# A change to a kernel

A Trainium2 kernel in raw Bass for eight cores. Each change is traced through the code before it is run; then its result is given, and at the end why.

## The inputs

From the reference program:

~~~python
D_MODEL = 1024
BATCH = 32
SEQ = 2048
DEPTH = 1
HEAD_DIM = 64
ROPE_THETA = 10000.0
BAND_BLOCK = 128
A_Q_HEADS = 8
A_KV_HEADS = 2
A_REP = A_Q_HEADS // A_KV_HEADS
A_WINDOW = 128
B_Q_HEADS = 8
B_KV_HEADS = 2
B_REP = B_Q_HEADS // B_KV_HEADS
CMP_BLOCK = 32
CMP_STRIDE = 16
CMP_HIDDEN = 256
SLC_BLOCK = 64
SLC_TOP_N = 16
B_WINDOW = 512
FFN_HIDDEN = ((-(-8 * D_MODEL // 3) + 255) // 256) * 256
ALPHA = (2 * DEPTH) ** 0.25
BETA = (8 * DEPTH) ** -0.25
LN_EPS = 1e-5
NEG = -1e30
BIG = 1e9
A_Q = A_Q_HEADS * HEAD_DIM
A_KV = A_KV_HEADS * HEAD_DIM
B_Q = B_Q_HEADS * HEAD_DIM
B_KV = B_KV_HEADS * HEAD_DIM
N_NSA_GATES = 3 * B_Q_HEADS
SPLIT_SIZES = (A_Q, A_KV, A_KV, B_Q, B_KV, B_KV, B_KV, B_KV, B_KV, B_KV, N_NSA_GATES, 2 * D_MODEL)
D_IN = A_Q + 2 * A_KV + B_Q + 6 * B_KV + N_NSA_GATES + 2 * D_MODEL
kernel_name = "hybrid_swa_sink_nsa_gated_deepnorm"
def setup_inputs(seed: int = 0) -> dict:
    key = jax.random.key(seed)
    ks = jax.random.split(key, 24)
    L = DEPTH
    def nrm(k, shape, scale):
        return jax.random.normal(k, shape, jnp.float32) * scale
    fan_c = CMP_BLOCK * HEAD_DIM
    return {
        "x": nrm(ks[0], (BATCH, SEQ, D_MODEL), 1.0),
        "w_in": nrm(ks[1], (L, D_MODEL, D_IN), D_MODEL ** -0.5),
        "sinks": nrm(ks[2], (L, A_Q_HEADS), 0.5),
        "cmp_pe_k": nrm(ks[3], (L, CMP_BLOCK, HEAD_DIM), 0.1),
        "cmp_w1_k": nrm(ks[4], (L, fan_c, CMP_HIDDEN), fan_c ** -0.5),
        "cmp_b1_k": nrm(ks[5], (L, CMP_HIDDEN), 0.01),
        "cmp_w2_k": nrm(ks[6], (L, CMP_HIDDEN, HEAD_DIM), CMP_HIDDEN ** -0.5),
        "cmp_pe_v": nrm(ks[7], (L, CMP_BLOCK, HEAD_DIM), 0.1),
        "cmp_w1_v": nrm(ks[8], (L, fan_c, CMP_HIDDEN), fan_c ** -0.5),
        "cmp_b1_v": nrm(ks[9], (L, CMP_HIDDEN), 0.01),
        "cmp_w2_v": nrm(ks[10], (L, CMP_HIDDEN, HEAD_DIM), CMP_HIDDEN ** -0.5),
        "w_proj_a": nrm(ks[11], (L, A_Q, D_MODEL), A_Q ** -0.5),
        "w_proj_b": nrm(ks[12], (L, B_Q, D_MODEL), B_Q ** -0.5),
        "w_out": nrm(ks[13], (L, D_MODEL, D_MODEL), BETA * D_MODEL ** -0.5),
        "ln1_g": 1.0 + nrm(ks[14], (L, D_MODEL), 0.01),
        "ln1_b": nrm(ks[15], (L, D_MODEL), 0.01),
        "w_gate": nrm(ks[16], (L, D_MODEL, FFN_HIDDEN), D_MODEL ** -0.5),
        "w_up": nrm(ks[17], (L, D_MODEL, FFN_HIDDEN), D_MODEL ** -0.5),
        "w_down": nrm(ks[18], (L, FFN_HIDDEN, D_MODEL), BETA * FFN_HIDDEN ** -0.5),
        "ln2_g": 1.0 + nrm(ks[19], (L, D_MODEL), 0.01),
        "ln2_b": nrm(ks[20], (L, D_MODEL), 0.01),
    }
~~~

## The kernel

This version passes the check below. Parts that the changes do not touch are left out, as marked.

~~~python
import numpy as np
from contextlib import ExitStack
import concourse.bass as bass
import concourse.mybir as mybir
from concourse.bass_utils import run_bass_kernel_spmd
F32 = mybir.dt.float32
BF16 = mybir.dt.bfloat16
AF = mybir.ActivationFunctionType
ALU = mybir.AluOpType
D = 1024
S = 2048
NT = 16
DH = 64
# ... lines 14 to 27 left out
def host_consts():
# ... lines 29 to 56 left out
    half = DH // 2
# ... lines 58 to 61 left out
    rope = np.stack([np.concatenate([cos] * 4, axis=0), np.concatenate([sin] * 4, axis=0)], axis=1)
# ... lines 63 to 79 left out
def host_weights(inp):
# ... lines 81 to 85 left out
    def first(name, idx):
# ... lines 87 to 96 left out
    for nm in ("qa", "qn"):
# ... lines 98 to 117 left out
    for kv in ("k", "v"):
        w1 = np.asarray(inp["cmp_w1_" + kv][0], np.float32)
# ... lines 120 to 127 left out
    for nm in ("ln1_g", "ln1_b", "ln2_g", "ln2_b"):
        out[nm] = np.ascontiguousarray(np.broadcast_to(np.asarray(inp[nm][0], np.float32)[None, :], (128, D)))
    return out
W_KC, W_VC, W_K1, W_KW, W_QA, W_QB, W_GM, W_P, W_G, W_U = 0, 1, 2, 4, 5, 9, 13, 29, 37, 59
# ... lines 132 to 175 left out
        self.handle = handle
# ... lines 177 to 179 left out
    def mark(self, *key, by=1):
        self.n += by
        self.marks[key] = self.n
        return by
    def at(self, *key):
        if self.known is None:
            return 0
        return self.known[key]
# ... lines 188 to 191 left out
    def wait_ge(self, sem, value):
        if value > self.passed.get(id(sem), 0):
            self.q.wait_ge(sem.handle, value)
            self.passed[id(sem)] = value
# ... lines 196 to 222 left out
    def __init__(self, d, item, part, parts, dur, after, place=None, block=None, ring=(6, 7)):
        self.d, self.ring = d, ring
        self.item, self.part, self.parts, self.dur = item, part, parts, dur
        self.open = set(after)
        self.place, self.block = place, block
        self.fresh, self.last_head = [], False
class Plan:
    RINGS = {"z": 2, "t": 3, "o": 4, "row": 3}
    LAG = {"pe": 0.25, "act": 0.15, "dve": 0.12, "pool": 0.12}
    def __init__(self):
        self.pe = []
        self.table = {"act": [], "dve": [], "pool": [], "sp": []}
        self.bank = {}
        self.before = {}
        self.user = [None] * 8
        self.first = [None] * 8
        self.count = {r: 0 for r in self.RINGS}
        self.t_user = []
        self.row_user = []
        self.rset, self.set_of, self.o_of, self.z_of = [], {}, {}, {}
        self.w_block = []
# ... lines 244 to 250 stand in the diff
            for g in range(2):
                self.units += block_units(c, g)
                self.bounds.append((len(self.units) + 1) // 2)
        self.pairs = [self.units[i:i + 2] for i in range(0, len(self.units), 2)]
        self.pair_of = {u: i // 2 for i, u in enumerate(self.units)}
# ... lines 256 to 258 left out
        self.block, self.d, self.ring = None, 0, (6, 7)
        self.done, self.ended = {}, {}
# ... lines 261 to 263 left out
    def task(self, eng, step, key, dur, after, rank=3, lag=None):
        self.tasks[eng].append(Task(self.d, step, key, dur, rank, self.LAG.get(eng, 0.0) if lag is None else lag, after))
# ... lines 266 to 269 left out
    def dense(self, item, dur, after=(), parts=1):
        for i in range(parts):
            self.lane["D"].append(Piece(self.d, item, i, parts, dur / parts, list(after) + [("w",) + w for w in self.blocks_of(item)]
                                        if i == 0 else (), "any", self.block, self.ring))
    def blocks_of(self, item):
        return [(j,) for j in self.w_of.get(item, [])]
    def turn(self, item, dur, after):
        self.turns.append(Piece(0, item, 0, 1, dur, after, "any"))
# ... lines 278 to 285 stand in the diff
            self.done["w", j] = 0.0
        self.w_last.append(items[-1])
        for it in items:
            self.w_of.setdefault(it, []).append(j)
    def t_slot(self, user):
        tj = self.take("t")
        self.t_user.append(user)
        if tj < 3:
            return tj, []
        b = self.t_user[tj - 3]
        return tj, [b + (1,) if b[0] == "act" else b]
    def kv(self, kv, tc):
        it = ("kv", kv, tc)
        self.dense(it, 1.75)
        self.task("act", ("kcl", kv, tc), ("kcl", kv, tc), 1.5, [("pe", it)] + ([("kcl", kv, tc - 1)] if tc else []), 1)
    def query_score(self, kinds, g, tc):
# ... lines 302 to 316 stand in the diff
        n = len(self.rset)
        self.rset.append((kind, k, tc))
        self.set_of[kind, k, tc] = n
        a, b = ("r", n, 0), ("r", n, 1)
        self.dense(a, 1.75, (), 2)
# ... lines 322 to 328 stand in the diff
            for h in range(2):
                zi = self.take("z")
                self.z_of[n, h] = zi
# ... lines 332 to 340 stand in the diff
        self.task("act", ("v", tt), ("v", tt), 0.75, [("pe", it)], 2)
    def comp(self, kv, hc):
        it = ("c1", kv, hc)
        self.dense(it, 1.75, [("kcl", kv, 3), ("w1", kv)])
        self.task("dve", ("cb", kv, hc), ("cb", kv, hc), 0.1, [("pe", it)], 0)
        room = [("h1", 0, hc)] if kv else []
# ... lines 347 to 358 left out
    def merge(self, c, fc):
# ... lines 360 to 362 left out
        tj, room = self.t_slot(("y", c, fc))
# ... lines 364 to 372 left out
        self.task("pool", ("y", c, fc, tj), ("y", c, fc), 1.3, [("tm", c, fc, 1)] + ([("pe", ("c2", 4 * c - 1, 1))] if c else []), 1)
    def row(self, what, tt):
        ri = self.take("row")
        self.row_user.append((what, tt))
    def row_load(self, ri):
        what, tt = self.row_user[ri]
# ... lines 379 to 384 stand in the diff
            after.append(("hst", tt))
        self.task("sp", (what, tt, ri), (what, tt) if not 24 <= ri < 27 else ("later", tt), 0.1, after, 2, 4.0)
        if 24 <= ri < 27:
            self.done[what, tt] = 0.0
        self.d = 0
    def norm(self, ln, tt, ri):
# ... lines 391 to 399 left out
    def c2(self, tt):
        ri = self.row_user.index(("xrow", tt))
# ... lines 402 to 410 left out
        it = ("htr", tt)
        self.turn(it, 0.5, [("hbf", tt)] + ([("pe", ("htr", tt - 1))] if tt else []))
        self.task("act", ("hT", tt), ("hT", tt), 1.02, [("pe", it)] + ([("hT", tt - 1)] if tt else []), 1)
    def channel(self, p, hc):
        for i in range(2):
            self.use((W_G, W_U)[i] + hc, [("gu", p, hc, tc, i) for tc in range(2)])
        tj, room = self.t_slot(("act", p, hc))
# ... lines 418 to 424 left out
    def down(self, tt):
        ri = self.row_user.index(("hrow", tt))
# ... lines 427 to 438 left out
    def attention(self):
        runs = 0
        for i, pair in enumerate(self.pairs):
            after, dur, pdur, pafter = set(), 0.0, 0.0, [("exp", i)]
# ... lines 443 to 446 left out
            for u in pair:
                kind, g, qt, kt = u
                n = self.set_of["q", {"a": g}.get(kind, 2 + g), qt // 4]
                first = {"a": max(0, qt - 1), "c": 0, "s": 0, "w": max(0, qt - 3)}[kind]
# ... lines 451 to 483 left out
    def stage(self, k, g, qt):
        kind = "a" if k == "stA" else "s"
        b = self.order_b(g, qt, 2)
        after = [("pe", ("S", self.pair_of[kind, b[0], b[1], b[1]]))] if b else []
# ... lines 488 to 493 left out
    def compressed(self, g, qt):
        b = self.order_b(g, qt, 2)
        pair = self.pair_of["c", g, qt, 0]
        after = [("pe", ("P", pair))] + ([("acc", "s") + b] if b else [])
# ... lines 498 to 523 left out
    def out_turn(self, a, g, qt, mark):
        it = ("otr", a, g, qt)
        c = qt // 4
        after = [mark]
# ... lines 528 to 533 left out
    def make(self):
# ... lines 535 to 539 left out
        for ri in range(32):
            self.row_load(ri)
        self.overlap()
        down = ("pe", ("dn", 8, 1))
        self.task("dve", ("start",), ("start",), 1.0, [("pe", ("c1", 1, 1))], 0)
        for kv in range(2):
# ... lines 546 to 552 stand in the diff
        self.prologue()
        self.ring = (6, 7)
        self.lane["D"][-1].last_head = True
        for c in range(4):
            for g in range(2):
                self.block = 2 * c + g
# ... lines 559 to 585 left out
        self.block, self.ring = 8, range(8)
# ... lines 587 to 597 left out
        for n, (kind, k, tc) in enumerate(self.rset):
# ... lines 599 to 618 left out
        self.block, self.d, self.ring = -2, -1, (0, 1, 2, 3)
# ... lines 620 to 626 left out
        for kv in range(2):
            self.use((W_KC, W_VC)[kv], [("kv", kv, tc) for tc in range(4)])
        for half in range(2):
# ... lines 630 to 640 left out
        for kv in range(2):
# ... lines 642 to 646 left out
        self.comp_out()
    def release(self, item):
        k = item[0]
# ... lines 650 to 656 stand in the diff
            return ("gx",) + item[1:]
        if k == "g":
            return ("tg",) + item[1:]
        if k == "p":
            return ("tm",) + item[1:]
        if k in ("c2", "dn"):
            return ("pre", 1 if k == "c2" else 2) + item[1:]
        if k == "htr":
            return ("hT",) + item[1:]
        if k in ("otr", "aug"):
            return ("tr", item)
        if k == "S":
            return ("exp", item[1])
        if k == "gu":
            return ("act" if item[4] else "silu",) + item[1:4]
        if item[1] == "a":
            return ("da",) + item[2:]
        if item[1] == "c":
# ... lines 675 to 681 stand in the diff
            self.first[b] = (d, item)
            self.before.setdefault(item, [])
        else:
            self.before.setdefault(item, []).append((self.user[b][0] - d, self.user[b][1]))
        self.user[b] = (d, item)
# ... lines 687 to 700 left out
    def choose(self, t):
        ended = ("pe", ("P", len(self.pairs) - 1)) in self.done
# ... lines 703 to 730 left out
        if p.block in (-2, -1, 8):
            return False
        at = self.now()
# ... lines 734 to 815 left out
    def push(self, eng, t, *step, d=0):
        self.table[eng].append((t, d, step))
    def finish_tables(self):
# ... lines 819 to 823 left out
        ended = self.ended
        for j in range(n):
            if j < 6:
                t, d = ended[self.w_last[j - 6]], 1
                self.push("sp", t + 0.1, "w", j, d=1)
# ... lines 829 to 842 stand in the diff
        t = ended["c2", 15, 1]
        self.push("sp", t, "wd")
# ... lines 845 to 852 stand in the diff
                if t >= T:
                    t, d = t - T, d - 1
# ... lines 855 to 859 left out
class Program:
    SEMS = [
        "p_dense", "p_score", "p_pv",
        "a_const", "a_z", "a_kc", "a_v", "a_gx", "a_gs", "a_kcmp", "a_exp", "a_tg", "a_hbf", "a_hT", "a_silu",
        "v_const", "v_step", "v_start", "v_cb", "v_gel", "v_h1", "v_t", "v_cva", "v_stage", "v_otok", "v_acc", "v_tmp",
# ... lines 865 to 871 stand in the diff
    def __init__(self, nseq, known):
        self.nseq = nseq
# ... lines 874 to 876 left out
        self.dr = {}
        for nm, shp in CONST_SPECS + WEIGHT_SPECS:
            self.dr[nm] = nc.dram_tensor(nm, list(shp), F32, kind="ExternalInput").ap()
        self.dr["x"] = nc.dram_tensor("x", [nseq, S, D], F32, kind="ExternalInput").ap()
        self.dr["xt"] = nc.dram_tensor("xt", [nseq, D, S], F32, kind="ExternalInput").ap()
        self.dr["out"] = nc.dram_tensor("out", [nseq, S, D], F32, kind="ExternalOutput").ap()
        for nm, shp in (("wblk", [N_BLK, 128, 8, 128]), ("wv", [128, 8, 408]), ("wout", [128, 8, D]), ("wd", [128, NHC, D]),
                        ("w1k", [128, 16, 256]), ("w1v", [128, 16, 256])):
            self.dr[nm + "_b"] = nc.dram_tensor(nm + "_b", shp, BF16, kind="Internal").ap()
        self.dr["h"] = nc.dram_tensor("h_rows", [nseq, S, D], F32, kind="Internal").ap()
        self.plan = Plan()
        self.begun = set()
        self.n_w = len(self.plan.w_block)
    def counts(self):
        return {name: sem.marks for name, sem in self.sems.items()}
    def at(self, name, off, shape, dt):
        return self.nc.alloc_sbuf_tensor_at(name, list(shape), dt, offset=self.base + off)
    def build(self):
        nc = self.nc
        with ExitStack() as es:
            E = es.enter_context
            self.ident = E(nc.sbuf_tensor("sb_ident", [128, 128], BF16))
            self.sel_bias = E(nc.sbuf_tensor("sb_sel_bias", [128, 8, 32], F32))
            self.cva = [E(nc.sbuf_tensor("sb_cva%d" % i, [128, 97], BF16)) for i in range(2)]
            self.w2k = E(nc.sbuf_tensor("sb_w2k", [128, 2, 64], BF16))
            self.w2v = E(nc.sbuf_tensor("sb_w2v", [128, 2, 64], BF16))
# ... lines 903 to 905 left out
            self.pet = E(nc.sbuf_tensor("sb_pet", [128, 2, 16], BF16))
# ... lines 907 to 910 left out
            self.pair = [E(nc.psum_tensor("bpair%d" % i, [128, 1024], F32)) for i in range(4)]
# ... lines 912 to 915 left out
            self.sems = {}
            for nm in names:
                self.sems[nm] = Sem(E(nc.semaphore(nm)), None if self.known is None else self.known[nm])
# ... lines 919 to 926 left out
        at = self.at
        self.xT = at("xT", M_XT, [128, 8, S], BF16)
        self.QB = [at("QB%d" % g, M_QB + 4096 * g, [128, 4, 512], BF16) for g in range(2)]
        self.Qn = [at("Qn%d" % g, M_QN + 4096 * g, [128, 4, 512], BF16) for g in range(2)]
        self.QA = [at("QA%d" % g, M_QA + 4096 * g, [128, 4, 512], BF16) for g in range(2)]
        self.kcmpV = at("kcmpV", M_KCMP, [128, 2, 16, 128], BF16)
        self.stA = [at("stA%d" % i, M_STA + 1024 * i, [128, 4, 128], BF16) for i in range(2)]
        self.stB = [at("stB%d" % i, M_STB + 3072 * i, [128, 12, 128], BF16) for i in range(2)]
# ... lines 935 to 939 left out
        self.zq = [at("zq%d" % i, M_ZQ + 1024 * i, [128, 512], BF16) for i in range(2)]
        self.ro = [at("ro%d" % i, M_O + 1024 * i, [128, 512], BF16) for i in range(4)]
        self.rope = [at("rope%d" % i, (M_ROPE0, M_ROPE1)[i], [128, 2, 512], F32) for i in range(2)]
# ... lines 943 to 949 left out
        self.wv = at("wv", M_OT + 8192, [128, 8, 408], BF16)
# ... lines 951 to 961 left out
        self.w1 = [at("w1k", M_PT - 16384, [128, 16, 256], BF16), at("w1v", M_PT - 8192, [128, 16, 256], BF16)]
# ... lines 963 to 965 left out
        for sq in range(-1, self.nseq + 1):
# ... lines 967 to 974 left out
    def tslot(self, sq, tj):
        return self.tt[self.slot(sq, tj, len(self.plan.t_user), 3)]
    def wait_t_free(self, eng, sq, tj):
        s = self.sems
        b = self.back(sq, tj, len(self.plan.t_user), 3)
        if b is None:
            return
        user = self.plan.t_user[b[1]]
        if user[0] == "ro":
            eng.wait_ge(s["g_ro"], s["g_ro"].at(b[0], user[1], user[2]))
        elif user[0] == "y":
            eng.wait_ge(s["g_y"], s["g_y"].at(b[0], user[1], user[2]))
        else:
            eng.wait_ge(s["v_act"], s["v_act"].at(b[0], user[1], user[2], 1))
    def pe_bank_free(self, pe, sq, item):
        s = self.sems
        for d, it in self.plan.before[item]:
            q = sq + d
            if not 0 <= q < self.nseq:
                continue
            k = it[0]
# ... lines 996 to 1002 stand in the diff
                pe.wait_ge(s["a_gx"], s["a_gx"].at(q, it[1], it[2]))
            elif k == "kcmp":
                pe.wait_ge(s["a_kcmp"], s["a_kcmp"].at(q))
            elif k == "cva":
# ... lines 1007 to 1035 left out
    def pool_constants(self, pool):
        s, g, dr = self.sems, self.nc.gpsimd, self.dr
        for c in range(4):
            if c < 3:
# ... lines 1040 to 1057 stand in the diff
        self.begun.add((sq, j, "pool"))
        self.wait_block_free(pool, sq, j)
        d = s["d_wc%d" % (j % 6)]
        self.nc.gpsimd.dma_start(out=self.wr[j % 6][:], in_=self.dr["wblk"][self.plan.w_block[j]]).then_inc(
            d.handle, d.mark(sq, j, by=16))
    def wait_block_free(self, eng, sq, j):
        s = self.sems
        b = self.back(sq, j, self.n_w, 6)
# ... lines 1066 to 1072 stand in the diff
        s = self.sems
        if (sq, c, "x") in self.begun:
            return
        self.begun.add((sq, c, "x"))
        if sq > 0:
            pool.wait_ge(s["p_dense"], s["p_dense"].at(sq - 1, ("gu", c // 2, NHC - 1, 1, 1)))
        src = self.dr["xt"][sq].rearrange("(k p) t -> p k t", p=128)
        d = s["d_xT%d" % c]
        self.nc.gpsimd.dma_start(out=self.xT[:, :, c * 512:(c + 1) * 512], in_=src[:, :, c * 512:(c + 1) * 512]).then_inc(
# ... lines 1082 to 1084 left out
    def pool_step(self, pool, sq, step):
        dr, s, g = self.dr, self.sems, self.nc.gpsimd
# ... lines 1087 to 1091 left out
        elif k == "w1":
            if sq == 0:
                for kv in range(2):
                    d = s["d_cast_w1" + "kv"[kv]]
                    g.dma_start(out=self.w1[kv][:], in_=dr["w1" + "kv"[kv]]).then_inc(d.handle, d.mark(sq, by=16))
        elif k == "wv":
            if sq == 0:
                g.dma_start(out=self.wv[:], in_=dr["wv"]).then_inc(s["d_cast_wv"].handle, s["d_cast_wv"].mark(sq, by=16))
        elif k == "eblk":
            if sq > 0:
                pool.wait_ge(s["p_dense"], s["p_dense"].at(sq - 1, self.last_down(sq - 1)))
            for i in range(2):
                g.dma_start(out=self.Ksl[64:96, i, :], in_=dr["eblk"]).then_inc(s["d_eblk"].handle, s["d_eblk"].mark(sq, by=16))
        elif k == "wout":
            if sq == 0:
                pool.wait_ge(s["p_dense"], s["p_dense"].at(sq, ("c1", 1, 1)))
                g.dma_start(out=self.Wout[:], in_=dr["wout"]).then_inc(
                    s["d_cast_wout"].handle, s["d_cast_wout"].mark(sq, by=16))
# ... lines 1110 to 1117 stand in the diff
                self.wait_down_region(pool, sq)
                g.dma_start(out=self.Wd[:, 2 * i:2 * i + 2, :], in_=dr["wd"][:, 2 * i:2 * i + 2, :]).then_inc(
                    s["d_cast_wd"].handle, s["d_cast_wd"].mark(sq, i, by=16))
        elif k == "ro":
# ... lines 1122 to 1124 left out
        elif k == "y":
            c, fc, tj = step[1:]
            t = self.tslot(sq, tj)
            pool.wait_ge(s["v_tm"], s["v_tm"].at(sq, c, fc, 1))
            if c > 0:
                pool.wait_ge(s["p_dense"], s["p_dense"].at(sq, ("c2", 4 * c - 1, 1)))
# ... lines 1131 to 1141 left out
    def wait_down_region(self, eng, sq):
        s = self.sems
        eng.wait_ge(s["p_dense"], s["p_dense"].at(sq, ("c2", NT - 1, 1)))
        if sq == 0:
            eng.wait_ge(s["d_store"], s["d_store"].at("wout"))
        for x in self.plan.rope_last[3]:
            eng.wait_ge(s["v_t"], s["v_t"].at(sq, *x))
    def stats(self, ln, tt):
        return self.lnst[:, 32 * (tt % 3):32 * (tt % 3) + 32]
    def pool_rotate(self, pool, sq, n, h, tj, oi):
# ... lines 1152 to 1158 stand in the diff
            pool.wait_ge(d, d.at(*b))
        if self.plan.rset[n][0] == "kw":
            pool.wait_ge(s["g_step"], s["g_step"].n)
# ... lines 1162 to 1171 left out
    def pool_branch(self, pool, sq, gr, qt, kind):
        s, g = self.sems, self.nc.gpsimd
# ... lines 1174 to 1182 left out
        if b is not None:
            pool.wait_ge(s["p_dense"], s["p_dense"].at(b[0], ("otr", "b", b[1], b[2])))
# ... lines 1185 to 1192 left out
    def sp_program(self):
        dr, s, q = self.dr, self.sems, self.nc.sync
        sp = Engine(q)
        for dst, src in ((self.sel_bias[:], "sel_bias"), (self.b1[:, 0:2], "b1k"), (self.b1[:, 2:4], "b1v"),
                         (self.esink[:], "sinks")):
            q.dma_start(out=dst, in_=dr[src]).then_inc(s["d_const_sp"].handle, s["d_const_sp"].mark("all", by=16))
        self.walk(sp, self.sp_step, self.plan.table["sp"])
# ... lines 1200 to 1206 stand in the diff
    def sp_step(self, sp, sq, step):
        dr, s, q = self.dr, self.sems, self.nc.sync
# ... lines 1209 to 1219 stand in the diff
        elif k == "ws":
            if sq == 0:
                j = step[1]
                d = s["d_ws%d" % (j % 6)]
                sp.wait_ge(s["d_wc%d" % (j % 6)], s["d_wc%d" % (j % 6)].at(sq, j))
                q.dma_start(out=dr["wblk_b"][self.plan.w_block[j]], in_=self.wr[j % 6][:]).then_inc(
# ... lines 1226 to 1229 left out
        elif k == "w1":
            kv = step[1]
            if sq > 0:
                sp.wait_ge(s["p_dense"], s["p_dense"].at(sq - 1, ("dn", 10, 1)))
                sp.wait_ge(s["d_keep_w1" + "kv"[kv]], s["d_keep_w1" + "kv"[kv]].at())
                d = s["d_w1" + "kv"[kv]]
                q.dma_start(out=self.w1[kv][:], in_=dr["w1%s_b" % "kv"[kv]]).then_inc(d.handle, d.mark(sq, by=16))
        elif k == "wv":
            if sq > 0:
                sp.wait_ge(s["p_dense"], s["p_dense"].at(sq - 1, self.last_down(sq - 1)))
                sp.wait_ge(s["d_keep_wv"], s["d_keep_wv"].at())
                q.dma_start(out=self.wv[:], in_=dr["wv_b"]).then_inc(s["d_wv"].handle, s["d_wv"].mark(sq, by=16))
        elif k == "wout":
            if sq > 0:
                sp.wait_ge(s["p_dense"], s["p_dense"].at(sq, ("c1", 1, 1)))
                sp.wait_ge(s["d_store"], s["d_store"].at("wout"))
                q.dma_start(out=self.Wout[:], in_=dr["wout_b"]).then_inc(s["d_wout"].handle, s["d_wout"].mark(sq, by=16))
        elif k == "wsout":
            if sq == 0:
                sp.wait_ge(s["d_cast_wout"], s["d_cast_wout"].at(sq))
                q.dma_start(out=dr["wout_b"], in_=self.Wout[:]).then_inc(s["d_store"].handle, s["d_store"].mark("wout", by=16))
        elif k == "wd":
            if sq > 0:
                self.wait_down_region(sp, sq)
                sp.wait_ge(s["d_store"], s["d_store"].at("wd"))
                for i in range(2):
                    q.dma_start(out=self.Wd[:, 11 * i:11 * i + 11, :], in_=dr["wd_b"][:, 11 * i:11 * i + 11, :]).then_inc(
                        s["d_wd"].handle, s["d_wd"].mark(sq, 10 * i, by=16))
        elif k == "wsd":
            if sq == 0:
                i = step[1]
                if i == 10:
                    sp.wait_ge(s["d_cast_wd"], s["d_cast_wd"].at(sq, i))
                    q.dma_start(out=dr["wd_b"], in_=self.Wd[:]).then_inc(s["d_store"].handle, s["d_store"].mark("wd", by=16))
# ... lines 1264 to 1276 left out
        elif k in ("xrow", "hrow"):
            tt, ri = step[1:]
            i = self.slot(sq, ri, 32, 3)
            b = self.back(sq, ri, 32, 3)
            if b is not None:
                what, t0 = self.plan.row_user[b[1]]
# ... lines 1283 to 1287 left out
            src = dr["x"]
            if k == "hrow":
                src = dr["h"]
# ... lines 1291 to 1293 left out
        else:
            tt, ri = step[1:]
            ln, what, dst = (1, "xrow", dr["h"]) if k == "hst" else (2, "hrow", dr["out"])
# ... lines 1297 to 1320 left out
    def sp_plain_queries(self, sp, sq, n, h, zi):
        s, q = self.sems, self.nc.sync
        kind, k, tc = self.plan.rset[n]
# ... lines 1324 to 1326 left out
        for j in range(4):
            q.dma_start(out=self.Qn[k - 2][32 * h:32 * h + 32, j, :], in_=z[32 * j:32 * j + 32, :]).then_inc(
                d.handle, d.mark(sq, zi, by=16))
        d.marks[(sq, "q", n, h)] = d.n
    def sp_rotated(self, sp, sq, n, h, oi):
        s, q = self.sems, self.nc.sync
        kind, k, tc = self.plan.rset[n]
# ... lines 1334 to 1336 left out
        if kind == "k1":
            for g in range(2):
                for dst, src in ((self.Kwa[64 + 32 * h:96 + 32 * h, g, ts_], o[32 * g:32 * g + 32, :]),
                                 (self.Ksl[32 * h:32 * h + 32, g, ts_], o[64 + 32 * g:96 + 32 * g, :])):
                    q.dma_start(out=dst, in_=src).then_inc(d.handle, d.mark(sq, oi, by=16))
        elif kind == "kw":
            for hf in range(2):
                for g in range(2):
                    q.dma_start(out=self.Kwa[32 * hf:32 * hf + 32, g, ts_], in_=o[64 * hf + 32 * g:64 * hf + 32 * g + 32, :]
                                ).then_inc(d.handle, d.mark(sq, oi, by=16))
        elif k < 2:
            self.wait_queries_read(sp, sq, "a", k, tc)
            for j in range(4):
                q.dma_start(out=self.QA[k][64 + 32 * h:96 + 32 * h, j, :], in_=o[32 * j:32 * j + 32, :]).then_inc(
                    d.handle, d.mark(sq, oi, by=16))
        else:
            self.wait_queries_read(sp, sq, "sw", k - 2, tc)
            for j in range(4):
                q.dma_start(out=self.QB[k - 2][32 * h:32 * h + 32, j, :], in_=o[32 * j:32 * j + 32, :]).then_inc(
# ... lines 1356 to 1361 left out
        item, part, parts = step
# ... lines 1363 to 1368 left out
    def pe_item(self, pe, sq, it, part, parts):
        s, t = self.sems, self.nc.tensor
# ... lines 1371 to 1373 left out
        n0, n1 = 8 * part // parts, 8 * (part + 1) // parts
        bank = self.bank[self.plan.bank[it]]
# ... lines 1376 to 1382 stand in the diff
            tc = it[2] if k == "kv" else it[1] if k == "g" else 2 * it[1] + it[3] if k == "gu" else self.plan.rset[it[1]][2]
            if k == "gu":
# ... lines 1385 to 1451 left out
        if part == parts - 1:
            i.then_inc(s["p_dense"].handle, s["p_dense"].mark(sq, it))
# ... lines 1454 to 1456 left out
    def pe_compress(self, pe, sq, kv, hc, bank):
        s, t = self.sems, self.nc.tensor
        d = s[("d_cast_w1" if sq == 0 else "d_w1") + "kv"[kv]]
        pe.wait_ge(d, d.at(sq))
        if sq == 0:
            pe.wait_ge(s["d_const_pool"], s["d_const_pool"].at("all"))
# ... lines 1463 to 1470 left out
    def pe_wait_keys(self, eng, sq, kind, kt):
        s = self.sems
        n = self.plan.set_of["kw" if kind == "w" else "k1", 0, kt // 4]
        for h in range(1 if kind == "w" else 2):
            d = s["d_o%d" % (self.plan.o_of[n, h] % 4)]
            eng.wait_ge(d, d.at(sq, "set", n, h))
# ... lines 1477 to 1482 stand in the diff
            q0 = qt % 4 * 128
            k = {"a": g, "c": 2 + g, "s": 2 + g, "w": 2 + g}[kind]
# ... lines 1485 to 1521 left out
        i.then_inc(s["p_score"].handle, s["p_score"].mark(sq, i_))
    def pe_values(self, pe, sq, i_):
        s, t = self.sems, self.nc.tensor
        pe.wait_ge(s["a_exp"], s["a_exp"].at(sq, i_))
# ... lines 1526 to 1530 left out
        for j, (kind, g, qt, kt) in enumerate(self.plan.pairs[i_]):
            first = {"a": max(0, qt - 1), "c": 0, "s": 0, "w": max(0, qt - 3)}[kind]
# ... lines 1533 to 1555 left out
    def act_step(self, act, sq, step):
# ... lines 1557 to 1609 left out
        elif k == "tg":
            c, fc, i, tj = step[1:]
# ... lines 1612 to 1615 left out
        elif k == "hbf":
            tt, ri, hi = step[1:]
# ... lines 1618 to 1629 left out
        else:
            p, hc, tc, tj = step[1:]
# ... lines 1632 to 1635 left out
    def act_compression_input(self, act, sq, kv, tc):
        s, a = self.sems, self.nc.scalar
        act.wait_ge(s["p_dense"], s["p_dense"].at(sq, ("kv", kv, tc)))
        src = self.bank[self.plan.bank["kv", kv, tc]].rearrange("p (b m q) -> p q m b", b=32, m=8, q=2)
# ... lines 1640 to 1657 left out
    def dve_run(self, dve, sq, step):
# ... lines 1659 to 1673 left out
                v.tensor_tensor(out=self.cbias[:, j:j + 1], in0=self.bank[self.plan.bank["c1", kv, hc]][:, 256:257],
                                in1=self.b1[:, j:j + 1], op=ALU.add).then_inc(s["v_cb"].handle, s["v_cb"].mark(kv, hc))
# ... lines 1676 to 1693 left out
            v.tensor_scalar(out=self.cva[g][0:127, 0:64], in0=self.bank[self.plan.bank["cva", g]][0:127, 0:64], scalar1=0.5,
                            scalar2=None, op0=ALU.mult).then_inc(s["v_cva"].handle, s["v_cva"].mark(sq, g))
        elif k in ("stA", "stB"):
# ... lines 1697 to 1707 left out
        elif k == "tm":
            c, fc, i, tj = step[1:]
            t = self.tslot(sq, tj)[:, i, :]
            dve.wait_ge(s["a_tg"], s["a_tg"].at(sq, c, fc, i))
            dve.wait_ge(s["p_dense"], s["p_dense"].at(sq, ("p", c, fc, i)))
            v.scalar_tensor_tensor(out=t, in0=t, scalar=1.0, in1=self.bank[self.plan.bank["p", c, fc, i]], op0=ALU.add,
                                   op1=ALU.mult).then_inc(s["v_tm"].handle, s["v_tm"].mark(sq, c, fc, i))
        elif k in ("pre", "pre2"):
            tt, hf, ri = step[1:]
# ... lines 1717 to 1720 left out
            dve.wait_ge(s["p_dense"], s["p_dense"].at(sq, (what, tt, hf)))
            v.scalar_tensor_tensor(out=x, in0=x, scalar=al, in1=self.bank[self.plan.bank[what, tt, hf]], op0=ALU.mult,
                                   op1=ALU.add).then_inc(s["v_pre"].handle, s["v_pre"].mark(sq, ln, tt, hf))
        elif k == "ln":
            ln, tt, ri = step[1:]
# ... lines 1726 to 1732 left out
        elif k == "norm":
            ln, tt, ri = step[1:]
# ... lines 1735 to 1739 left out
        elif k == "addb":
            ln, tt, ri = step[1:]
# ... lines 1742 to 1746 left out
        else:
            p, hc, tc, tj = step[1:]
            if (p, hc, tc) == (0, 0, 0):
                dve.wait_ge(s["g_ot"], s["g_ot"].at(sq, 1, NT - 1))
            dve.wait_ge(s["a_silu"], s["a_silu"].at(sq, p, hc, tc))
            dve.wait_ge(s["p_dense"], s["p_dense"].at(sq, ("gu", p, hc, tc, 1)))
# ... lines 1753 to 1780 stand in the diff
        b = self.before_b(sq, g, qt, 2)
        if k == "stA":
            if b is not None:
                dve.wait_ge(s["p_score"], s["p_score"].at(b[0], pl.pair_of["a", b[1], b[2], b[2]]))
            st = self.stA[qt % 2]
# ... lines 1786 to 1796 left out
        for kind, j, kt, src in (("s", 0, qt, self.Ksl), ("w", 4, qt, self.Kwa), ("w", 8, qt - 4, self.Kwa)):
# ... lines 1798 to 1803 left out
    def dve_mixer_a(self, dve, sq, g, qt):
        s, v = self.sems, self.nc.vector
# ... lines 1806 to 1814 left out
        if b is not None:
            dve.wait_ge(s["p_dense"], s["p_dense"].at(b[0], ("otr", "a", b[1], b[2])))
        v.tensor_tensor(out=self.otA[self.a_slot(sq, g, qt)][:].rearrange("p (h c) -> p h c", c=64), in0=pv[:, :, 0:64],
                        in1=rden.unsqueeze(2).to_broadcast([128, 4, 64]), op=ALU.mult).then_inc(
            s["v_otok"].handle, s["v_otok"].mark(sq, g, qt))
    def dve_compressed(self, dve, sq, g, qt):
        s, v = self.sems, self.nc.vector
# ... lines 1822 to 1903 left out
def build_program(nseq=SEQ_PER_CORE):
    first = Program(nseq, None)
# ... lines 1906 to 1927 left out
~~~

## The check

Each version is built for the chip and then run in the instruction-level simulator with its race detector on. The run must end, and the outputs must be finite and agree with the reference within bounds. A version can fail by a data race, a semaphore race, a deadlock, NaN or inf, wrong values, a read of memory that it has not written, or a refusal by the build. The simulator fills memory that was never written with NaN and refuses most reads of bytes that still belong to an earlier tile. The race detector takes semaphore waits and drains, with what follows from them, as order. Queue order serves between TensorE's matmuls and transposes, except in the row-tile case below; on another engine it does not order a compute instruction's write after an earlier compute instruction's read, whatever the distance. It also counts as data races, when nothing orders them, two engines on one PSUM bank and 32-partition quadrant, reads included; two matmuls from different row tiles of one tiling mode into one bank and quadrant; and two Pool instructions in which different Q7 cores both read or both write the same 16 partitions, the cores being counted from each operand's start partition. A wait on an engine's compute instruction covers its earlier compute instructions. Most reads of SBUF or PSUM bytes last written under another tensor's name are refused, padding included.

## Change 1, to the kernel above

~~~diff
--- before.py
+++ after.py
@@ -244,7 +244,8 @@
         self.w_of = {}
         self.w_last = []
         self.w_seen = {}
-        self.w_first = []
+        self.w_cast = []
+        self.w_store = []
         self.units = []
         self.bounds = [0]
         for c in range(4):
@@ -278,8 +279,12 @@
     def use(self, block, items):
         j = len(self.w_block)
         self.w_block.append(block)
-        self.w_first.append(block not in self.w_seen)
-        self.w_seen.setdefault(block, j)
+        uses = self.w_block.count(block)
+        early = block < W_GM
+        self.w_cast.append(uses == 1 or early and uses == 2)
+        self.w_store.append(uses == 2 if early else uses == 1)
+        if self.w_store[j]:
+            self.w_seen[block] = j
         if j >= 6:
             self.task("sp", ("w", j), ("w", j), 0.1, [("pe", self.w_last[j - 6])], 1, 3.0)
         else:
@@ -302,15 +307,12 @@
         if tc == 0:
             return []
         return [("pe", ("S", max(i for u, i in self.pair_of.items() if u[0] in kinds and u[1] == g and u[2] // 4 == tc - 1)))]
-    def half(self, n, h, after):
+    def half(self, n, h, tj):
         kind, k, tc = self.rset[n]
-        kw = kind == "kw"
-        tj, room = self.t_slot(("ro", n, h))
-        self.task("dve", ("rope", n, h, tj), ("rope", n, h), 2.1 if kw else 1.4, after + room, 2)
         oi = self.take("o")
         self.o_of[n, h] = oi
-        self.task("pool", ("ro", n, h, tj, oi), ("ro", n, h), 2.6 if kw else 1.3,
-                  [("rope", n, h)] + ([("od", oi - 4)] if oi >= 4 else []), 2)
+        self.task("pool", ("ro", n, h, tj, oi), ("ro", n, h), 2.6 if kind == "kw" else 1.3,
+                  [("rope", n, 0 if kind == "kw" else 1)] + ([("od", oi - 4)] if oi >= 4 else []), 2)
         room = self.query_score("a" if k < 2 else "sw", k % 2, tc) if kind == "q" else []
         self.task("sp", ("od", n, h, oi), ("od", oi), 0.35, [("ro", n, h)] + room, 1, 2.0)
     def rope_set(self, kind, k, tc):
@@ -322,7 +324,9 @@
         u = self.rope_use(kind, tc)
         first = [("rope table", u)]
         if kind == "kw":
-            self.half(n, 0, first + [("pe", a)])
+            tj, room = self.t_slot(("ro", n, 0))
+            self.task("dve", ("rope", n, 0, tj, tj), ("rope", n, 0), 2.1, first + room + [("pe", a)], 2)
+            self.half(n, 0, tj)
             return
         self.dense(b, 1.75, (), 2)
         if kind == "q" and k >= 2:
@@ -332,9 +336,12 @@
                 self.task("act", ("zq", n, h, zi), ("zq", n, h), 0.59, [("pe", (a, b)[h])] +
                           ([("qd", zi - 2)] if zi >= 2 else []) + ([("zq", n, 0)] if h else []), 1)
                 self.task("sp", ("qd", n, h, zi), ("qd", zi), 0.35, [("zq", n, h)] + self.query_score("c", k - 2, tc), 1, 2.0)
-            first.append(("zq", n, 1))
-        self.half(n, 0, first + [("pe", b)])
-        self.half(n, 1, [("rope", n, 0)])
+        t0, room0 = self.t_slot(("ro", n, 0))
+        t1, room1 = self.t_slot(("ro", n, 1))
+        self.task("dve", ("rope", n, 0, t0, t1), ("rope", n, 0), 1.4, first + room0 + room1 + [("pe", a)], 2)
+        self.task("dve", ("rope", n, 1, t0, t1), ("rope", n, 1), 1.4, [("rope", n, 0), ("pe", b)], 2)
+        self.half(n, 0, t0)
+        self.half(n, 1, t1)
     def value(self, tt):
         it = ("v", tt)
         self.dense(it, 1.4, [("wv",)], 2)
@@ -379,6 +386,8 @@
         b = self.row_user[ri - 3]
         self.d = -1 if ri >= 27 else 0
         after = [("hst" if b[0] == "xrow" else "out", b[1])]
+        if ri < 3:
+            after.append(("pe", ("S", self.bounds[1])))
         if b[0] == "xrow":
             after.append(("hbf", b[1]))
         if what == "hrow" and self.d == 0:
@@ -546,7 +555,7 @@
             self.task("sp", ("w1", kv), ("w1", kv), 0.1, [("pe", ("dn", 10, 1))], 1, 6.0 + 5.0 * kv)
         self.task("sp", ("wv",), ("wv",), 0.1, [down], 1, 6.0)
         self.task("sp", ("rope", 1), ("rope table", 1), 0.1, [down], 1, 4.0)
-        self.task("sp", ("lnw", 1), ("lnw", 1), 0.1, [("addb", 2, 8)], 2, 4.0)
+        self.task("sp", ("lnw", 1), ("lnw", 1), 0.1, [("addb", 2, 8), ("pe", ("S", self.bounds[1]))], 2, 4.0)
         self.task("sp", ("lnw", 2), ("lnw", 2), 0.1, [("addb", 1, NT - 1)], 2, 4.0)
         self.task("pool", ("eblk",), ("eblk",), 0.6, [down], 3)
         self.block, self.ring = -1, range(8)
@@ -650,7 +659,7 @@
         if k == "kv":
             return ("kcl",) + item[1:]
         if k == "r":
-            return ("rope", item[1], 0 if self.rset[item[1]][0] == "kw" else 1)
+            return ("rope",) + item[1:]
         if k in ("v", "kcmp", "cva"):
             return item
         if k == "c1":
@@ -675,7 +684,14 @@
             return ("dc",) + item[2:]
         return ("db", item[1]) + item[2:]
     def empty(self, b):
-        return self.user[b] is None or self.release(self.user[b][1]) in self.done
+        if self.user[b] is None:
+            return True
+        item = self.user[b][1]
+        if item[0] == "r" and self.plain(item[1]) and ("zq",) + item[1:] not in self.done:
+            return False
+        return self.release(item) in self.done
+    def plain(self, n):
+        return self.rset[n][0] == "q" and self.rset[n][1] >= 2
     def claim(self, d, item, b):
         self.bank[item] = b
         if self.user[b] is None:
@@ -829,14 +845,14 @@
             else:
                 t, d = ended[self.w_last[j - 6]], 0
             self.push("pool", t + 0.3, "w", j, d=d)
-            if self.w_first[j]:
+            if self.w_store[j]:
                 self.push("sp", t + 6.0, "ws", j, d=d)
         for c in range(4):
             self.push("pool", ended["gu", c // 2, NHC - 1, 1, 1] + 0.2 + 0.1 * c, "xT", c, d=1)
         self.push("sp", max(self.done[("rope",) + x] for x in self.rope_last[2]), "rope", 0, d=1)
-        for nm in ("w1", "wv"):
+        for nm in ("w1", "wv", "masks"):
             self.push("pool", 0.1, nm)
-        t = ended["c1", 1, 1]
+        t = ended["S", self.bounds[1]]
         self.push("sp", t, "wout")
         self.push("pool", t, "wout")
         self.push("sp", t + 20.0, "wsout")
@@ -845,8 +861,8 @@
         for i in range(11):
             self.push("pool", t + 12.0 * i / 2, "wd", i)
             self.push("sp", t + 12.0 * i / 2 + 9.0, "wsd", i)
-        for i, nm in enumerate(("w1k", "w1v", "wv")):
-            self.push("pool", ended["dn", 2 + 2 * i, 0], "keep", nm)
+        for i, nm in enumerate(("w1k", "w1v", "wv", W_KC, W_VC)):
+            self.push("pool", ended["dn", 2 + i, 0], "keep", nm)
         for eng, rows in self.table.items():
             out = []
             for i, (t, d, step) in enumerate(rows):
@@ -865,7 +881,7 @@
         "v_tr", "v_selb", "v_tm", "v_pre", "v_ln", "v_nrm", "v_row", "v_act",
         "g_step", "g_ro", "g_acc", "g_ot", "g_y", "g_std",
         "d_const_sp", "d_const_pool", "d_w1k", "d_w1v", "d_wv", "d_wout", "d_wd", "d_eblk", "d_ln", "d_store",
-        "d_keep_w1k", "d_keep_w1v", "d_keep_wv",
+        "d_keep_w1k", "d_keep_w1v", "d_keep_wv", "d_keep_kc", "d_keep_vc", "d_mask",
         "d_cast_w1k", "d_cast_w1v", "d_cast_wv", "d_cast_wout", "d_cast_wd",
     ]
     SLOTS = {"d_xT": 4, "d_wr": 6, "d_wc": 6, "d_ws": 6, "d_rope": 2, "d_z": 2, "d_o": 4, "d_ld": 3, "d_st": 3}
@@ -996,7 +1012,9 @@
             if k == "kv":
                 pe.wait_ge(s["a_kc"], s["a_kc"].at(q, it[1], it[2]))
             elif k == "r":
-                pe.wait_ge(s["v_t"], s["v_t"].at(q, it[1], 0 if self.plan.rset[it[1]][0] == "kw" else 1))
+                pe.wait_ge(s["v_t"], s["v_t"].at(q, it[1], it[2]))
+                if self.plan.plain(it[1]):
+                    pe.wait_ge(s["a_z"], s["a_z"].at(q, it[1], it[2]))
             elif k == "v":
                 pe.wait_ge(s["a_v"], s["a_v"].at(q, it[1]))
             elif k == "c1":
@@ -1040,18 +1058,22 @@
                 self.pool_block(pool, 0, 2 * c)
                 self.pool_block(pool, 0, 2 * c + 1)
             self.pool_input(pool, 0, c)
+        for dst, src in ((self.ident[:], "ident"), (self.w2k[:], "w2k"), (self.w2v[:], "w2v"), (self.pet[:, 0, :], "petk"),
+                         (self.pet[:, 1, :], "petv")):
+            g.dma_start(out=dst, in_=dr[src]).then_inc(s["d_const_pool"].handle, s["d_const_pool"].mark("all", by=16))
         g.memset(self.mhalf[:], -0.5).then_inc(s["g_step"].handle, s["g_step"].mark())
+    def pool_masks(self, pool):
+        s, g, dr = self.sems, self.nc.gpsimd, self.dr
         pool.wait_ge(s["v_const"], s["v_const"].at("all"))
-        for dst, src in ((self.ident[:], "ident"), (self.w2k[:], "w2k"), (self.w2v[:], "w2v"), (self.pet[:, 0, :], "petk"),
-                         (self.pet[:, 1, :], "petv"), (self.stA[0][0:64], "maska"), (self.stA[1][0:64], "maska"),
-                         (self.stB[0][64:128], "maskb"), (self.stB[1][64:128], "maskb"), (self.kcmpV[64:128, 0], "maskc"),
-                         (self.kcmpV[64:128, 1], "maskc"), (self.QA[0][0:64], "pick64"), (self.QA[1][0:64], "pick64"),
-                         (self.QB[0][96:128], "pick32"), (self.QB[1][96:128], "pick32"), (self.Qn[0][64:128], "pick16"),
-                         (self.Qn[1][64:128], "pick16"), (self.cva[0][:, 64:97], "ovaug"), (self.cva[1][:, 64:97], "ovaug")):
-            g.dma_start(out=dst, in_=dr[src]).then_inc(s["d_const_pool"].handle, s["d_const_pool"].mark("all", by=16))
+        for dst, src in ((self.QA[0][0:64], "pick64"), (self.stA[0][0:64], "maska"), (self.stA[1][0:64], "maska"),
+                         (self.kcmpV[64:128, 0], "maskc"), (self.Qn[0][64:128], "pick16"), (self.cva[0][:, 64:97], "ovaug"),
+                         (self.cva[1][:, 64:97], "ovaug"), (self.stB[0][64:128], "maskb"), (self.stB[1][64:128], "maskb"),
+                         (self.QB[0][96:128], "pick32"), (self.QA[1][0:64], "pick64"), (self.kcmpV[64:128, 1], "maskc"),
+                         (self.Qn[1][64:128], "pick16"), (self.QB[1][96:128], "pick32")):
+            g.dma_start(out=dst, in_=dr[src]).then_inc(s["d_mask"].handle, s["d_mask"].mark("all", by=16))
     def pool_block(self, pool, sq, j):
         s = self.sems
-        if sq > 0 or not self.plan.w_first[j]:
+        if sq > 0 or not self.plan.w_cast[j]:
             return
         if (sq, j, "pool") in self.begun:
             return
@@ -1066,7 +1088,7 @@
         if b is None:
             return
         eng.wait_ge(s["p_dense"], s["p_dense"].at(b[0], self.plan.w_last[b[1]]))
-        if b[0] == 0 and self.plan.w_first[b[1]]:
+        if b[0] == 0 and self.plan.w_store[b[1]]:
             d = s["d_ws%d" % (b[1] % 6)]
             eng.wait_ge(d, d.at(b[0], b[1]))
     def pool_input(self, pool, sq, c):
@@ -1110,8 +1132,15 @@
         elif k == "keep":
             if sq == 0:
                 nm = step[1]
-                d = s["d_keep_" + nm]
-                g.dma_start(out=dr[nm + "_b"], in_=dr[nm]).then_inc(d.handle, d.mark(by=16))
+                if nm in (W_KC, W_VC):
+                    d = s[("d_keep_kc", "d_keep_vc")[nm]]
+                    g.dma_start(out=dr["wblk_b"][nm], in_=dr["wblk"][nm]).then_inc(d.handle, d.mark(by=16))
+                else:
+                    d = s["d_keep_" + nm]
+                    g.dma_start(out=dr[nm + "_b"], in_=dr[nm]).then_inc(d.handle, d.mark(by=16))
+        elif k == "masks":
+            if sq == 0:
+                self.pool_masks(pool)
         elif k == "wd":
             if sq == 0:
                 i = step[1]
@@ -1152,7 +1181,7 @@
         s, g = self.sems, self.nc.gpsimd
         t = self.tslot(sq, tj)
         o = self.ro[oi % 4]
-        pool.wait_ge(s["v_t"], s["v_t"].at(sq, n, h))
+        pool.wait_ge(s["v_t"], s["v_t"].at(sq, n, 0 if self.plan.rset[n][0] == "kw" else 1))
         b = self.back(sq, oi, 44, 4)
         if b is not None:
             d = s["d_o%d" % (oi % 4)]
@@ -1200,7 +1229,7 @@
         for i in range(3):
             sp.wait_ge(s["d_st%d" % i], s["d_st%d" % i].at("out", i))
         sp.wait_ge(s["d_store"], s["d_store"].at("wd"))
-        for nm in ("w1k", "w1v", "wv"):
+        for nm in ("w1k", "w1v", "wv", "kc", "vc"):
             sp.wait_ge(s["d_keep_" + nm], s["d_keep_" + nm].at())
         for i in range(6):
             sp.wait_ge(s["d_ws%d" % i], s["d_ws%d" % i].at("last"))
@@ -1209,11 +1238,15 @@
         k = step[0]
         if k == "w":
             j = step[1]
-            if sq > 0 or not self.plan.w_first[j]:
+            if sq > 0 or not self.plan.w_cast[j]:
                 self.wait_block_free(sp, sq, j)
                 blk = self.plan.w_block[j]
-                j0 = self.plan.w_seen[blk]
-                sp.wait_ge(s["d_ws%d" % (j0 % 6)], s["d_ws%d" % (j0 % 6)].at(0, j0))
+                if blk in (W_KC, W_VC):
+                    d = s[("d_keep_kc", "d_keep_vc")[blk]]
+                    sp.wait_ge(d, d.at())
+                else:
+                    j0 = self.plan.w_seen[blk]
+                    sp.wait_ge(s["d_ws%d" % (j0 % 6)], s["d_ws%d" % (j0 % 6)].at(0, j0))
                 i = self.slot(sq, j, self.n_w, 6)
                 d = s["d_wr%d" % i]
                 q.dma_start(out=self.wr[i][:], in_=dr["wblk_b"][blk]).then_inc(d.handle, d.mark(sq, j, by=16))
@@ -1376,7 +1409,7 @@
         w = []
         for j in self.plan.w_of.get(it, []):
             i = self.slot(sq, j, self.n_w, 6)
-            d = s["d_wc%d" % i] if sq == 0 and self.plan.w_first[j] else s["d_wr%d" % i]
+            d = s["d_wc%d" % i] if sq == 0 and self.plan.w_cast[j] else s["d_wr%d" % i]
             pe.wait_ge(d, d.at(sq, j))
             w.append(self.wr[i])
         if k in ("kv", "r", "g", "gu"):
@@ -1477,6 +1510,8 @@
     def pe_scores(self, pe, sq, i_):
         s, t = self.sems, self.nc.tensor
         self.pe_bank_free(pe, sq, ("S", i_))
+        if sq == 0 and i_ == 0:
+            pe.wait_ge(s["d_mask"], s["d_mask"].at("all"))
         for j, (kind, g, qt, kt) in enumerate(self.plan.pairs[i_]):
             sb = self.bank[2 * (i_ % 2) + j]
             sh = sb.rearrange("p (h c) -> p h c", c=128)
@@ -1753,28 +1788,33 @@
             v.tensor_tensor(out=self.actv[:, 4 * tc:4 * tc + 4, hc, :], in0=self.tslot(sq, tj)[:, tc, :].rearrange("p (a b) -> p a b", b=128),
                             in1=self.bank[self.plan.bank["gu", p, hc, tc, 1]].rearrange("p (a b) -> p a b", b=128), op=ALU.mult).then_inc(
                 s["v_act"].handle, s["v_act"].mark(sq, p, hc, tc))
-    def dve_rope(self, dve, sq, n, h, tj):
+    def dve_rope(self, dve, sq, n, h, t0, t1):
         s, v = self.sems, self.nc.vector
         kind, k, tc = self.plan.rset[n]
-        t = self.tslot(sq, tj)
         u = self.plan.rope_use(kind, tc)
         tab = self.rope[u % 2]
-        a = self.bank[self.plan.bank["r", n, 0]]
-        dve.wait_ge(s["d_rope%d" % (u % 2)], s["d_rope%d" % (u % 2)].at(sq, u))
-        self.wait_t_free(dve, sq, tj)
-        dve.wait_ge(s["p_dense"], s["p_dense"].at(sq, ("r", n, 0 if kind == "kw" else 1)))
+        a = self.bank[self.plan.bank["r", n, h]]
+        if h == 0:
+            dve.wait_ge(s["d_rope%d" % (u % 2)], s["d_rope%d" % (u % 2)].at(sq, u))
+            self.wait_t_free(dve, sq, t0)
+            if kind != "kw":
+                self.wait_t_free(dve, sq, t1)
+        dve.wait_ge(s["p_dense"], s["p_dense"].at(sq, ("r", n, h)))
+        x, y = self.tslot(sq, t0), self.tslot(sq, t1)
         if kind == "kw":
-            v.tensor_tensor(out=t[:, 0, :], in0=a, in1=tab[:, 0, :], op=ALU.mult)
-            v.tensor_tensor(out=t[0:64, 1, :], in0=a[64:128, :], in1=tab[64:128, 1, :], op=ALU.mult)
-            v.tensor_tensor(out=t[64:128, 1, :], in0=a[0:64, :], in1=tab[0:64, 1, :], op=ALU.mult).then_inc(
+            v.tensor_tensor(out=x[:, 0, :], in0=a, in1=tab[:, 0, :], op=ALU.mult)
+            v.tensor_tensor(out=x[0:64, 1, :], in0=a[64:128, :], in1=tab[64:128, 1, :], op=ALU.mult)
+            v.tensor_tensor(out=x[64:128, 1, :], in0=a[0:64, :], in1=tab[0:64, 1, :], op=ALU.mult).then_inc(
                 s["v_t"].handle, s["v_t"].mark(sq, n, h))
             return
-        b = self.bank[self.plan.bank["r", n, 1]]
-        if kind == "q" and k >= 2:
-            dve.wait_ge(s["a_z"], s["a_z"].at(sq, n, 1))
-        v.tensor_tensor(out=t[:, 0, :], in0=a if h == 0 else b, in1=tab[:, 0, :], op=ALU.mult)
-        v.tensor_tensor(out=t[:, 1, :], in0=b if h == 0 else a, in1=tab[:, 1, :], op=ALU.mult).then_inc(
-            s["v_t"].handle, s["v_t"].mark(sq, n, h))
+        if h == 0:
+            v.tensor_tensor(out=x[:, 0, :], in0=a, in1=tab[:, 0, :], op=ALU.mult)
+            v.tensor_tensor(out=y[:, 1, :], in0=a, in1=tab[:, 1, :], op=ALU.mult).then_inc(
+                s["v_t"].handle, s["v_t"].mark(sq, n, 0))
+            return
+        v.tensor_tensor(out=x[:, 1, :], in0=a, in1=tab[:, 1, :], op=ALU.mult)
+        v.tensor_tensor(out=y[:, 0, :], in0=a, in1=tab[:, 0, :], op=ALU.mult).then_inc(
+            s["v_t"].handle, s["v_t"].mark(sq, n, 1))
     def dve_stage(self, dve, sq, k, g, qt):
         s, v = self.sems, self.nc.vector
         pl = self.plan
~~~

### Trace

1. The diff, hunk by hunk.
 - `w_first` becomes `w_cast`/`w_store`: blocks below `W_GM`=13 are cast on uses 1 and 2 and stored on use 2; `w_seen` holds the stored use.
 - `half` loses its DVE task; `rope_set` makes the rope tasks, each with two t slots in a two-half set.
 - `row_load`, `lnw`: extra dependency on `("S", bounds[1])`.
 - `release`, `empty`, `plain`: bank of `("r",n,h)` freed per half, plus `zq` for plain queries.
 - `finish_tables`: `masks` step, `wout` later, `keep` of W_KC, W_VC.
 - SEMS: `d_keep_kc`, `d_keep_vc`, `d_mask`.
 - `pe_bank_free`: waits `v_t` per half, and `a_z` per half if plain.
 - `pool_constants` split; `pool_masks` on `d_mask`.
 - `pool_block`, `wait_block_free`, `pool_step`, end of SP, `sp_step`, `pe_item`: follow the new lists; `pool_rotate` waits `v_t` of (n,1), or (n,0) for `kw`.
 - `pe_scores`: wait on `d_mask` at sq 0, pair 0.
 - `dve_rope`: rewritten around one bank per half.

2. Block casts. Can a load from `wblk_b` precede its store? Take a block below 13 used four times. Use 1: Pool casts, no store. Use 2: Pool casts again, `w_store` true, `ws` waits `d_wc`, then writes `wblk_b`. Use 3: SP waits `d_ws` at `(0, j0)`, j0 being use 2, then loads. Block W_KC or W_VC has one visible `use`, so it never reaches use 2 and would have no `w_seen`; the branch `if blk in (W_KC, W_VC)` takes `d_keep_kc/vc` instead, and the `keep` step fills `wblk_b[nm]`. A block at or above 13 stores on use 1. Uses of blocks 2 to 12 stand partly in lines left out; nothing printed contradicts two uses.

3. Slot reuse of `wr`. The next writer of slot j%6 calls `wait_block_free`: `p_dense` of the last reader, and `d_ws` only where `w_store` is set. A cast without a store has PE as its only reader, so the first wait covers it. `pe_item` selects `d_wc` for `w_cast`, `d_wr` otherwise, matching the writer. Closed.

4. Constants. `d_const_pool` now totals 5 × 16 = 80, and `at("all")` is the last mark. `ident`, `w2k`, `w2v`, `pet` no longer follow the `v_const` wait. Does DVE memset those tensors? The memsets are in lines left out; the printed lines show none. The 14 mask DMAs total 224 on `d_mask` after the `v_const` wait. Readers on PE of `QA`, `stA`, `stB`, `kcmpV`, `Qn` masks are score matmuls, and the first of them waits for 224. `cva` columns 64:97 are read by the value matmuls, which follow the scores on PE's queue. In the printed lines DVE writes `cva` columns 0:64 only. Closed on what is printed.

5. T slots for ropes. For a two-half set, t0 and t1 are consecutive in a ring of 3. At h=0 both `wait_t_free` calls run before writing `x[:,0]` and `y[:,1]`; h=1 writes `x[:,1]` and `y[:,0]`. So x = (a·cos, b·sin) and y = (b·cos, a·sin), the earlier pairs. `pool_rotate` waits `v_t` of (n,1) for both halves, or (n,0) for `kw`, so both planes are complete. The slots' earlier users are at index −3, which precedes both, so no wait circle arises there. `kw` passes `tj, tj`; only x is written. Closed.

6. Bank release. Rope h reads only bank `("r",n,h)`: h=0 uses a twice, h=1 uses b (named a) twice. PE's reuse waits `v_t(n,h)` and, for plain queries, `a_z(n,h)`. Both readers are covered for the overwrite.

7. The two readers of one plain-query bank. For `kind == "q" and k >= 2` ACT has `("zq", n, h, zi)`, depending on `("pe", (a, b)[h])`; it consumes the bank of half h, and the new `a_z` waits in `pe_bank_free` say the same. Previously `first.append(("zq", n, 1))` ordered the DVE task behind both, and the code held `dve.wait_ge(s["a_z"], s["a_z"].at(sq, n, 1))`. Both are gone. What remains in `dve_rope` at h=0: `d_rope`, `wait_t_free` (that is `g_ro`, `g_y` or `v_act` of earlier users), and `p_dense` at `("r", n, 0)`. At h=1: `p_dense` at `("r", n, 1)` alone. Does any of these imply `a_z(n,h)`?

8. Test. `p_dense` at `("r",n,h)` is the very matmul that `zq` waits for, so it precedes `zq` and says nothing about its end. `g_ro` of earlier t users stems from earlier ropes, so it cannot follow the `zq` of this n either. For h=1, `p_dense ("r",n,1)` could imply `a_z` only of earlier copies, not of this half. The other direction: can `zq` wait on `v_t(n,h)`? The `zq` body is in lines left out, and no hunk edits `act_step`; in the earlier version DVE's rope waited for `a_z(n,1)`, so a `zq` wait on the same rope would have hung the passing kernel. Nothing orders the pair.

9. Consequence. Take the first set with k=2, h=0: once PE increments `p_dense` for `("r",n,0)`, ACT reads all of that bank into `zq` and DVE reads `in0=a`, the same 128 partitions, all four quadrants. The Trainium skill's PSUM page states that reads against reads on one bank × quadrant by two engines raise `PSUM_COLLISION`, ScalarE with VectorE included. The check counts such a pair as a data race. It recurs for both halves, k=2 and 3, every chunk.

10. Remaining places. `wout` later still waits `c1` on both queues, and only the table time moves. `sp` final waits cover kc and vc, both incremented by `keep` at sq 0. `S` with `bounds[1]` is a valid pair index, being half the first block's units. No cycle is seen in these.

11. Forecast. The missing `a_z` wait leaves ACT and DVE reading one PSUM bank with no order on any plain query set. That is independent of the schedule, since no semaphore path joins them. The unseen memsets of step 4 are only a possibility. The run is expected to be stopped by the race detector on the bank conflict.

Verdict before the run: it fails with a data race (chance of passing: 4 in 100).

### Result

The version failed with a data race.

~~~text
PsumBankConflict: PSUM bank conflict (core 0): DVE READ(bpair2) and the earlier Activation READ(bpair2) both use PSUM bank 4, partitions 0-31, and nothing orders them: the earlier instruction is Activation instruction #2 and engine DVE is only synchronized with Activation instructions through #1.
Prior Instruction I-39503 : ACT TensorCopy out=[dt.bfloat16@zq0_71_set:[[512, 128], [1, 512]]] in=[dt.float32@bpair2_set:[[1024, 128], [1, 512]]]  update:S[a_z]++1
Current Instruction I-44943 : DVE TensorTensor out=[dt.float32@t0_68_set:[[1024, 128], [1, 512]]] in=[dt.float32@bpair2_set:[[1024, 128], [1, 512]], dt.float32@rope0_77_set:[[1024, 128], [1, 512]]] op=AluOpType.mult 
~~~

## Trying a fix

Steps 7 to 9 found this: ACT I-39503 writes `zq0` while DVE I-44943 ropes from `bpair2`, bank 4, ordered only through Activation #1. A repair can put `a_z` per half in `dve_rope` and the matching `zq` dependencies in the plan.

~~~diff
--- before.py
+++ after.py
@@ -339,6 +339,7 @@
         t0, room0 = self.t_slot(("ro", n, 0))
         t1, room1 = self.t_slot(("ro", n, 1))
-        self.task("dve", ("rope", n, 0, t0, t1), ("rope", n, 0), 1.4, first + room0 + room1 + [("pe", a)], 2)
-        self.task("dve", ("rope", n, 1, t0, t1), ("rope", n, 1), 1.4, [("rope", n, 0), ("pe", b)], 2)
+        z = [[("zq", n, i)] if self.plain(n) else [] for i in range(2)]
+        self.task("dve", ("rope", n, 0, t0, t1), ("rope", n, 0), 1.4, first + room0 + room1 + [("pe", a)] + z[0], 2)
+        self.task("dve", ("rope", n, 1, t0, t1), ("rope", n, 1), 1.4, [("rope", n, 0), ("pe", b)] + z[1], 2)
         self.half(n, 0, t0)
         self.half(n, 1, t1)
@@ -1801,4 +1802,6 @@
                 self.wait_t_free(dve, sq, t1)
         dve.wait_ge(s["p_dense"], s["p_dense"].at(sq, ("r", n, h)))
+        if self.plan.plain(n):
+            dve.wait_ge(s["a_z"], s["a_z"].at(sq, n, h))
         x, y = self.tslot(sq, t0), self.tslot(sq, t1)
         if kind == "kw":
~~~

Each DVE read of a plain-query bank now follows the ACT copy of that half, and the plan places the rope task after the same copy, so the new wait should not run against the queue orders. No semaphore or buffer is added. The schedule shifts, and the moved constants, block casts and table reuse rest partly on left-out lines where a second fault could still hide. Passing is the likelier outcome. Chance of passing: 72 in 100.

The patched version passed the check.

The run confirms that the `a_z` waits and the `zq` dependencies, handed in together, close the race, and no second fault showed; the patched version was not run on a chip. The patch cures the fault. It gives up the overlap of ACT's copy and DVE's rope on one half, while the rope of half 0 still starts without the matmul and the copy of half 1; the rope of half 1 follows that of half 0, as in change 1. The `a_z` wait in `pe_bank_free` and the `zq` test in `empty` are now redundant.

## Why change 1 failed

The Trainium skill's PSUM page gives the deciding rule: two engines on one bank and quadrant at once collide, ScalarE read with VectorE read included, and colliding readers mostly get wrong data. Before the change, DVE's `a_z` wait at `(sq, n, 1)` covered both halves' copies. On a chip the results would be at risk where the reads overlap (not run).

The trace in hindsight. Steps 7 and 8 decided it, and both hold. Recounted: 5 × 16 = 80 and 14 × 16 = 224 hold.

Step 8 rested on the left-out `zq` body and inferred that it holds no wait on the rope; the pass of the patched version, in which DVE waits for that copy, bears this out. Step 9's recurrence over both halves and every chunk is not run, since one pair was reported. The patched version keeps the early constant DMAs and the cast lists, so its pass settles for the simulator step 4's doubt about memsets in left-out lines. It also shows no fault from step 2's uses of blocks 2 to 12, though their number stays unseen.

To carry over. When a PSUM consumer is split so that each half starts on its own matmul, check every other engine that reads or writes the same bank and quadrant. A wait on the producing matmul does not order two readers, and a wait that guards only PE's reuse of the bank does not either.
